# A change to a kernel

A Trainium2 kernel in Tile for eight cores. Each change is traced through the code before it is run; then its result is given, and at the end why.

## The inputs

From the reference program:

~~~python
D_MODEL = 1024
BATCH = 1
SEQ = 256
DEPTH = 1
ATTN_HEADS = 8
ATTN_WIDTH = D_MODEL // 2
ATTN_HEAD_DIM = ATTN_WIDTH // ATTN_HEADS
MLSTM_HEADS = 4
MLSTM_WIDTH = D_MODEL - ATTN_WIDTH
MLSTM_HEAD_DIM = MLSTM_WIDTH // MLSTM_HEADS
IN_COLS = 3 * ATTN_WIDTH + 2 * MLSTM_WIDTH
CONV_WIDTH = 4
MLSTM_CHUNK = 64
MOBA_BLOCK = 256
MOBA_TOPK = 3
MOBA_QCHUNK = 32
D_FF = ((8 * D_MODEL // 3 + 127) // 128) * 128
N_MOD = 9
EPS = 1e-6
kernel_name = 'hymba_moba_mlstm_macaron_adaln'
_first_inputs = setup_float32
_narrow_inputs = setup_float32
~~~

The reference program's inputs, by name, type and shape, before any split over the cores:

~~~text
x: bfloat16 [1, 256, 1024]
c: bfloat16 [1, 1024]
w_ada: bfloat16 [1, 1024, 9216]
b_ada: bfloat16 [1, 9216]
ffn1_norm: bfloat16 [1, 1024]
ffn1_w_gate: bfloat16 [1, 1024, 2816]
ffn1_w_up: bfloat16 [1, 1024, 2816]
ffn1_w_down: bfloat16 [1, 2816, 1024]
mix_norm: bfloat16 [1, 1024]
w_in: bfloat16 [1, 1024, 2560]
conv_w: bfloat16 [1, 4, 512]
conv_b: bfloat16 [1, 512]
w_q_m: bfloat16 [1, 4, 128, 128]
w_k_m: bfloat16 [1, 4, 128, 128]
w_v_m: bfloat16 [1, 4, 128, 128]
w_if: bfloat16 [1, 1536, 8]
b_if: bfloat16 [1, 8]
mlstm_norm: bfloat16 [1, 512]
mlstm_skip: bfloat16 [1, 512]
attn_norm: bfloat16 [1, 512]
w_out: bfloat16 [1, 1024, 1024]
ffn2_norm: bfloat16 [1, 1024]
ffn2_w_gate: bfloat16 [1, 1024, 2816]
ffn2_w_up: bfloat16 [1, 1024, 2816]
ffn2_w_down: bfloat16 [1, 2816, 1024]
final_norm: bfloat16 [1024]
~~~

## The kernel

This version passes the check below.

~~~python
import math
from concourse import bass, mybir
BF = mybir.dt.bfloat16
FH = mybir.dt.float16
F32 = mybir.dt.float32
I32 = mybir.dt.int32
AF = mybir.ActivationFunctionType
ALU = mybir.AluOpType
AX = mybir.AxisListType
ET = mybir.EngineType
ALL = ("core_a", "core_b", "hbm")
HEAD = ("core_a", "core_b")
EPS = 1e-6
PIECES = ((0, 4), (4, 6), (6, 8))
def input_shard_spec():
    return {
        "x": (None, ALL, None),
        "c": (None, ALL),
        "w_ada": (None, ALL, None),
        "ffn1_w_gate": (None, None, ALL),
        "ffn1_w_up": (None, None, ALL),
        "ffn1_w_down": (None, ALL, None),
        "ffn2_w_gate": (None, None, ALL),
        "ffn2_w_up": (None, None, ALL),
        "ffn2_w_down": (None, ALL, None),
        "conv_w": (None, None, HEAD),
        "conv_b": (None, HEAD),
        "w_q_m": (None, HEAD, None, None),
        "w_k_m": (None, HEAD, None, None),
        "w_v_m": (None, HEAD, None, None),
        "w_if": (None, HEAD, None),
        "mlstm_norm": (None, HEAD),
        "mlstm_skip": (None, HEAD),
    }
def kernel(tc, ins, outs):
    nc = tc.nc
    G = [list(range(8))]
    V, S, PE, GP, SP = nc.vector, nc.scalar, nc.tensor, nc.gpsimd, nc.sync
    def after(dma, ev):
        tc.add_manual_dep(dma.ins, ev.ins.name, mybir.DependencyInfo(mybir.DependencyClass.Sync, mybir.DependencyReason.DATA), reason="load order")
    with (
        tc.sbuf_pool(name="sb", bufs=1) as sb,
        tc.psum_pool(name="pa", bufs=8) as pa,
    ):
        def ps(name):
            return pa.tile([128, 512], F32, name=name, tag="a")
        def pst(name, dt=BF):
            return pa.tile([128, 1024], dt, name=name, tag="a")
        def T(name, shape, dt=F32):
            return sb.tile(list(shape), dt, name=name)
        ag1 = T("ag1", [128, 8, 16])
        ag2 = T("ag2", [128, 8, 8])
        ag3 = T("ag3", [128, 8, 16])
        ag4 = T("ag4", [128, 8, 32])
        h1a = [T(f"h1{h}", [128, 8, 128], FH) for h in "ab"]
        r1 = [T(f"r1{i}", [128, 8, 32 * (b - a)], BF) for i, (a, b) in enumerate(PIECES)]
        h2a = [T(f"h2{h}", [128, 8, 128], FH) for h in "ab"]
        gr = T("gr", [128, 8, 4])
        mixar = T("mixar", [128, 4, 32], BF)
        mixmr = T("mixmr", [128, 8, 32], BF)
        h3a = [T(f"h3{h}", [128, 8, 128], BF) for h in "ab"]
        r2 = [T(f"r2{i}", [128, 8, 32 * (b - a)], BF) for i, (a, b) in enumerate(PIECES)]
        yall = [T(f"yall{h}", [32, 8, 256], BF) for h in "abcd"]
        shared = [ag1, ag2, ag3, ag4, *h1a, *r1, *h2a, gr, mixar, mixmr, *h3a, *r2, *yall]
        ct = T("ct", [128, 1], BF)
        ada = T("ada", [128, 9216], BF)
        rows = T("rows", [80, 128], BF)
        wg1, wu1, wg2, wu2 = (T(n, [128, 8, 352], BF) for n in ("wg1", "wu1", "wg2", "wu2"))
        wd1, wd2 = (T(n, [128, 3, 1024], BF) for n in ("wd1", "wd2"))
        win = T("win", [128, 8, 448], BF)
        woa = T("woa", [128, 4, 1024], BF)
        wom = T("wom", [128, 4, 1024], BF)
        xown = T("xown", [32, 1024], BF)
        wqkv = T("wqkv", [128, 3, 128], BF)
        rows2 = T("rows2", [31, 128], BF)
        an = T("an", [128, 4], BF)
        wif = T("wif", [128, 3, 8], BF)
        bif = T("bif", [1, 8], BF)
        with (
            tc.collective(replica_groups=G, shared_outs=[t[:] for t in shared], sems=len(shared)) as cc,
            tc.manual_schedule(engines={ET.PE, ET.Activation, ET.DVE, ET.Pool, ET.SP}),
        ):
            sems = dict(zip([id(t) for t in shared], cc.sems))
            def exchange(dst, src, repeat=None, rearrange=None, sizes=None):
                kw = dict(repeat=repeat) if repeat else dict(rearrange=rearrange)
                s = sems[id(dst)]
                n = cc.remote_dma_broadcast_einops(dst[:], src, remote_sem=s, sizes=sizes, **kw)
                cc.wait_inc(s, n, acquire=[dst[:]])
            def allgather(dst, src):
                exchange(dst, src, repeat="R p f -> S p R f")
            def alltoall(dst, src):
                exchange(dst, src, rearrange="R p S f -> S p R f")
            wa = ins["w_ada"][0]
            def ld(dst, src, ev=None, eng=SP):
                d = eng.dma_start(out=dst, in_=src)
                if ev is not None:
                    after(d, ev)
                return d
            def kp(src):
                return src.rearrange("(k p) f -> p k f", p=128)
            def ld_ada(c0, c1, ev=None):
                ld(ada[:, c0 * 128:c1 * 128], wa[:, c0 * 128:c1 * 128], ev)
            def ld_down(dst, src, ev=None):
                ld(dst[:, 0:2, :], kp(src[0][0:256, :]), ev)
                ld(dst[0:96, 2, :], src[0][256:352, :], ev)
            S.preload_act_table_set("natural_log_exp_and_others")
            ld_ada(0, 16)
            ld(ct[:], ins["c"][0].rearrange("(p o) -> p o", o=1), eng=S)
            ld(xown[:], ins["x"][0])
            ld(rows[0:72, :], ins["b_ada"][0].rearrange("(r f) -> r f", f=128), eng=S)
            ld(rows[72:80, :], ins["ffn1_norm"][0].rearrange("(r f) -> r f", f=128), eng=S)
            wgs, wus = kp(ins["ffn1_w_gate"][0]), kp(ins["ffn1_w_up"][0])
            ld(wg1[:, 0:4], wgs[:, 0:4])
            ld(wif[:], ins["w_if"][0].rearrange("(w p) g -> p w g", p=128))
            ld(wu1[:, 0:2], wus[:, 0:2])
            ident = T("ident", [128, 128], BF)
            identh = T("identh", [128, 128], FH)
            identf = T("identf", [128, 128])
            onesb = T("onesb", [128, 128], BF)
            onesf = T("onesf", [128, 256])
            tri = T("tri", [128, 256])
            ntri = T("ntri", [128, 256])
            mask = T("mask", [128, 256], BF)
            maskT = T("maskT", [128, 384], BF)
            xm = T("xm", [128, 260], FH)
            nonesb = T("nonesb", [1, 128], BF)
            trib = T("trib", [128, 256], BF)
            ntrib = T("ntrib", [128, 256], BF)
            vm = T("vm", [128, 2, 129], BF)
            zrow = T("zrow", [1, 256])
            epst = T("epst", [128, 1])
            lneps = T("lneps", [128, 1])
            dummy = T("dummy", [128, 256], BF)
            V.memset(dummy[:], 0.0)
            GP.memset(ident[:], 0.0)
            GP.affine_select(ident[:], ident[:], pattern=[[1, 128]], compare_op=ALU.not_equal, fill=1.0, base=0, channel_multiplier=-1)
            V.memset(epst[:], EPS)
            V.memset(lneps[:], math.log(EPS))
            V.memset(onesb[:], 1.0)
            V.memset(onesf[:], 1.0)
            V.memset(mask[:], 0.0)
            V.memset(maskT[:], 0.0)
            V.memset(xm[:, 0:4], 0.0)
            V.memset(vm[:, :, 128:129], 1.0)
            V.memset(zrow[:], 0.0)
            V.memset(nonesb[:], -1.0)
            V.memset(ntri[:], -1.0)
            GP.affine_select(tri[:], onesf[:], pattern=[[1, 256]], compare_op=ALU.is_ge, fill=0.0, base=0, channel_multiplier=-1)
            GP.affine_select(ntri[:], ntri[:], pattern=[[1, 256]], compare_op=ALU.is_ge, fill=0.0, base=0, channel_multiplier=-1)
            GP.affine_select(mask[:, 128:256], mask[:, 128:256], pattern=[[-1, 128]], compare_op=ALU.is_ge, fill=-1e30, base=0, channel_multiplier=1)
            GP.affine_select(maskT[:, 0:128], maskT[:, 0:128], pattern=[[1, 128]], compare_op=ALU.is_ge, fill=-1e30, base=0, channel_multiplier=-1)
            GP.affine_select(maskT[:, 256:384], maskT[:, 256:384], pattern=[[1, 128]], compare_op=ALU.is_ge, fill=-1e30, base=0, channel_multiplier=-1)
            V.tensor_copy(identh[:], ident[:])
            V.tensor_copy(identf[:], ident[:])
            V.tensor_copy(trib[:], tri[:])
            V.tensor_copy(ntrib[:], ntri[:])
            def warm(n):
                p = ps("warm")
                for _ in range(n):
                    PE.matmul(p[:, 0:256], lhsT=dummy[:, 0:128], rhs=dummy[:], start=True, stop=True)
            def rsqrt(nm, src, scale, shape):
                x, y = T(nm + "x", shape), T(nm + "y", shape)
                S.activation(x[:], src, AF.Ln, scale=scale, bias=epst[0:shape[0], :])
                S.activation(y[:], x[:], AF.Exp, scale=-0.5)
                return y
            mods = T("mods", [128, 72])
            cons = T("cons", [128, 80])
            def ada_mm(c0, c1, nm, copy):
                p = ps(nm + "p")
                n = c1 - c0
                for j in range(n):
                    PE.matmul(p[:, j:j + 1], lhsT=ada[:, (c0 + j) * 128:(c0 + j + 1) * 128], rhs=ct[:], start=True, stop=True)
                snd = T(nm + "s", [128, n])
                return copy(snd[:], p[:, 0:n]), snd
            def ada_piece(c0, c1, dst, nm, copy):
                e, snd = ada_mm(c0, c1, nm, copy)
                allgather(dst, snd[:])
                return e
            def ada_sum(c0, c1, src, nm):
                t = T(nm + "t", [128, c1 - c0])
                V.tensor_reduce(t[:], src[:].rearrange("p r c -> p c r"), axis=AX.X, op=ALU.add)
                V.tensor_tensor(mods[:, c0:c1], t[:], cons[:, c0:c1], ALU.add)
            def norm_scale(nm, sc_col, norm):
                t = T(nm, [128, 8])
                V.scalar_tensor_tensor(t[:], in0=mods[:, sc_col:sc_col + 8], scalar=1.0, in1=norm, op0=ALU.add, op1=ALU.mult)
                return t
            ss = T("ss", [32, 2])
            junk = T("junk", [32, 1024], BF)
            warm(12)
            S.activation(junk[:, 0:384], xown[:, 0:384], AF.Square, accum_out=ss[:, 0:1])
            V.scalar_tensor_tensor(junk[:, 384:1024], in0=xown[:, 384:1024], scalar=1.0, in1=xown[:, 384:1024], op0=ALU.mult, op1=ALU.mult, accum_out=ss[:, 1:2])
            ev1, ad1s = ada_mm(0, 16, "ad1", S.copy)
            allgather(ag1, ad1s[:])
            ld(wg1[:, 4:8], wgs[:, 4:8], ev1)
            for j, n in enumerate(("w_q_m", "w_k_m", "w_v_m")):
                ld(wqkv[:, j, :], ins[n][0, 0])
            ld(wu1[:, 2:4], wus[:, 2:4])
            V.tensor_tensor(ss[:, 0:1], ss[:, 0:1], ss[:, 1:2], ALU.add)
            rst = rsqrt("n1", ss[:, 0:1], 1.0 / 1024, [32, 1])
            S.preload_act_table_set("silu_and_others")
            warm(4)
            tpc = pst("consT")
            PE.transpose(tpc[:, 0:80], rows[:], ident[0:80, 0:80])
            V.tensor_copy(cons[:], tpc[:, 0:80])
            dg1 = T("dg1", [32, 32], FH)
            V.tensor_scalar(dg1[:], identh[0:32, 0:32], rst[:, 0:1], None, op0=ALU.mult)
            warm(4)
            xT = [ps("xTa"), ps("xTb")]
            for k in range(8):
                PE.matmul(xT[(k // 2) % 2][:, k * 32:(k + 1) * 32], lhsT=xown[:, k * 128:(k + 1) * 128], rhs=dg1[:], start=True, stop=True)
            warm(9)
            ada_sum(0, 16, ag1, "ad1")
            A1 = norm_scale("A1", 8, cons[:, 72:80])
            for h in range(2):
                o = T(f"n1h{h}", [128, 128], FH)
                for k in range(4 * h, 4 * h + 4):
                    src = xT[(k // 2) % 2][:, k * 32:(k + 1) * 32]
                    dst = o[:, (k % 4) * 32:(k % 4) * 32 + 32]
                    if k % 4 < 2:
                        V.tensor_scalar(dst, src, A1[:, k:k + 1], mods[:, k:k + 1], op0=ALU.mult, op1=ALU.add)
                    else:
                        evh = S.activation(dst, src, AF.Identity, scale=A1[:, k:k + 1], bias=mods[:, k:k + 1])
                allgather(h1a[h], o[:])
            ld(wu1[:, 4:8], wus[:, 4:8], evh)
            ld_ada(16, 24, evh)
            ld_down(wd1, ins["ffn1_w_down"], evh)
            def chunk(t, k):
                return t[k // 4][:, :, (k % 4) * 32:(k % 4) * 32 + 32]
            FT = ((0, 128), (128, 128), (256, 96))
            def ffn(nm, rhs, wg, wu, wd, gcol, recv, mid=None, post=None):
                act = T(nm + "act", [128, 3, 256], BF)
                sg = T(nm + "sg", [128, 3, 256])
                hg = T(nm + "hg", [128, 8])
                pg = [ps(nm + "pg") for _ in FT]
                for i, (f0, fs) in enumerate(FT):
                    for k in range(4):
                        PE.matmul(pg[i][0:fs, 0:256], lhsT=wg[:, k, f0:f0 + fs], rhs=rhs(k), start=k == 0, stop=False)
                for i, (f0, fs) in enumerate(FT):
                    for k in range(4, 8):
                        PE.matmul(pg[i][0:fs, 0:256], lhsT=wg[:, k, f0:f0 + fs], rhs=rhs(k), start=False, stop=k == 7)
                    S.activation(sg[0:fs, i, :], pg[i][0:fs, 0:256], AF.Silu)
                S.preload_act_table_set("natural_log_exp_and_others")
                for i, (f0, fs) in enumerate(FT):
                    pu = ps(nm + "pu")
                    for k in range(8):
                        PE.matmul(pu[0:fs, 0:256], lhsT=wu[:, k, f0:f0 + fs], rhs=rhs(k), start=k == 0, stop=k == 7)
                    V.tensor_tensor(act[0:fs, i, :], sg[0:fs, i, :], pu[0:fs, 0:256], ALU.mult)
                    if i == 0 and mid:
                        mid()
                    if i == 1:
                        if post:
                            post()
                        V.tensor_scalar(hg[:], mods[:, gcol:gcol + 8], 1.0, 0.5, op0=ALU.add, op1=ALU.mult)
                part = [T(f"{nm}part{i}", [128, 8, 32 * (b - a)], BF) for i, (a, b) in enumerate(PIECES)]
                pd = {}
                def down(d, i):
                    f0, fs = FT[i]
                    if d not in pd:
                        pd[d] = ps(nm + "pd")
                    PE.matmul(pd[d][:, 0:256], lhsT=wd[0:fs, i, d * 128:(d + 1) * 128], rhs=act[0:fs, i, :], start=i == 0, stop=i == 2)
                for i in range(2):
                    for d in range(3):
                        down(d, i)
                for d in range(3):
                    down(d, 2)
                for q, (a, b) in enumerate(PIECES):
                    for d in range(a, b):
                        if d >= 3:
                            for i in range(3):
                                down(d, i)
                        o = part[q][:, :, (d - a) * 32:(d - a) * 32 + 32]
                        pv = pd[d][:, 0:256].rearrange("p (s t) -> p s t", s=8)
                        if d % 2:
                            e = V.tensor_scalar(o, pv, hg[:, d:d + 1], None, op0=ALU.mult)
                        else:
                            e = S.activation(o, pv, AF.Copy, scale=hg[:, d:d + 1])
                    alltoall(recv[q], part[q][:])
                return e
            def recv_sum(p, recv):
                for r in range(8):
                    PE.matmul(p, lhsT=ident[:], rhs=recv[:, r, :], start=False, stop=r == 7, skip_group_check=True)
            def b3(ap, n=4):
                return ap.unsqueeze(2).to_broadcast([128, n, 32])
            def r3(t):
                return t[:].unsqueeze(1).to_broadcast([128, 4, 32])
            def k3(ap):
                return ap.rearrange("p (k t) -> p k t", t=32)
            class Norm:
                def __init__(self, nm):
                    self.nm = nm
                    self.sq = T(nm + "sq", [128, 256], BF)
                    self.u = [T(f"{nm}u{h}", [128, 128]) for h in "ab"]
                    self.p = ps(nm + "ss")
                def square(self, src, a, b):
                    S.activation(self.sq[:, a * 32:b * 32], src, AF.Square)
                def sum(self, a, b):
                    for k in range(a, b):
                        PE.matmul(self.p[:, 0:32], lhsT=onesb[:], rhs=self.sq[:, k * 32:(k + 1) * 32], start=k == 0, stop=k == 7)
                def scale(self, src, A, a, b):
                    c = (a % 4) * 32
                    V.tensor_tensor(k3(self.u[a // 4][:, c:c + 32 * (b - a)]), k3(src), b3(A[:, a:b], b - a), ALU.mult)
                def finish(self):
                    self.r = rsqrt(self.nm, self.p[:, 0:32], 1.0 / 1024, [128, 32])
            def norm_send(n, dst, dt, sh=None):
                n.finish()
                S.preload_act_table_set("silu_and_others")
                for h in range(2):
                    o = T(f"{n.nm}h{h}", [128, 128], dt)
                    e = V.tensor_tensor(k3(o[:] if sh is None else n.u[h][:]), k3(n.u[h][:]), r3(n.r), ALU.mult)
                    if sh is not None:
                        e = V.tensor_tensor(k3(o[:]), k3(n.u[h][:]), b3(mods[:, sh + 4 * h:sh + 4 * h + 4]), ALU.add)
                    allgather(dst[h], o[:])
                return e
            vec = T("vec", [128, 31])
            diag = T("diag", [128, 4, 128], BF)
            wT = T("wT", [128, 3, 128], BF)
            wif16 = T("wif16", [128, 3, 16], BF)
            b16 = T("b16", [1, 16], BF)
            wgate = T("wgate", [128, 32], BF)
            bgate = T("bgate", [128, 16])
            w16 = wif16[:].rearrange("p w (h d g) -> p w h d g", h=4, d=2)
            wv8 = wif[:].rearrange("p w (g h) -> p w h g", g=2)
            bi16 = b16[:].rearrange("p (h d g) -> p h d g", h=4, d=2)
            bi8 = bif[:].rearrange("p (g h) -> p h g", g=2)
            pid = SP.partition_id()
            wi = kp(ins["w_in"][0])
            def ld_win(c0, n, off, ev=None):
                ld(win[:, :, c0:c0 + n], wi[:, :, bass.ds(off, n)], ev)
            ld(bif[:], ins["b_if"][0:1, :], evh, eng=GP)
            ld(rows2[0:4, :], ins["conv_w"][0], eng=GP)
            ld(rows2[4:5, :], ins["conv_b"][0:1, :], eng=GP)
            ld(rows2[5:6, :], ins["mlstm_skip"][0:1, :], eng=GP)
            ld(rows2[6:7, :], ins["mlstm_norm"][0:1, :], eng=GP)
            for i, n in enumerate(("mix_norm", "ffn2_norm")):
                ld(rows2[7 + 8 * i:15 + 8 * i, :], ins[n][0].rearrange("(r f) -> r f", f=128), eng=GP)
            ld(rows2[23:31, :], ins["final_norm"].rearrange("(r f) -> r f", f=128), eng=GP)
            ld(an[:], ins["attn_norm"][0].rearrange("(q c) -> q c", c=4), eng=GP)
            def f1_mid():
                ev = ada_piece(16, 24, ag2, "ad2", V.tensor_copy)
                ld_ada(24, 40, ev)
                ld_win(0, 128, 1536 + (pid // 2) * 128)
                ld_win(128, 64, pid * 64)
            def f1_post():
                ada_sum(16, 24, ag2, "ad2")
            ev2 = ffn("f1", lambda k: chunk(h1a, k), wg1, wu1, wd1, 16, r1, mid=f1_mid, post=f1_post)
            ld_win(192, 64, 1024 + pid * 64, ev2)
            ld_win(320, 128, 2048 + (pid // 2) * 128, ev2)
            ada_piece(24, 40, ag3, "ad3", V.tensor_copy)
            tp, tp2 = pst("prep"), pst("prep2")
            PE.transpose(tp2[:, 0:31], rows2[:], ident[0:31, 0:31])
            V.tensor_copy(vec[:], tp2[:, 0:31])
            for d in range(2):
                for w in range(3):
                    V.tensor_copy(w16[:, w, :, d, :], wv8[:, w])
                V.tensor_scalar(bi16[:, :, d, :], bi8, 0.25, None, op0=ALU.mult)
            ada_sum(24, 40, ag3, "ad3")
            A2 = norm_scale("A2", 32, vec[:, 7:15])
            sh2, bsh = T("sh2", [128, 8], FH), T("bsh", [128, 3])
            V.tensor_copy(sh2[:], mods[:, 24:32])
            x1 = T("x1", [128, 256])
            x1p = [ps(f"f1pr{q}")[:, 0:32 * (b - a)] for q, (a, b) in enumerate(PIECES)]
            n2 = Norm("n2")
            for q, (a, b) in enumerate(PIECES):
                for k in range(a, b):
                    PE.matmul(x1p[q][:, (k - a) * 32:(k - a) * 32 + 32], lhsT=xown[:, k * 128:(k + 1) * 128], rhs=ident[0:32, 0:32], start=k == a, stop=False, skip_group_check=True)
            for q, (a, b) in enumerate(PIECES):
                recv_sum(x1p[q], r1[q])
                n2.square(x1p[q], a, b)
                n2.scale(x1p[q], A2, a, b)
                if q == 1:
                    for j in range(3):
                        PE.transpose(tp[:, j * 128:(j + 1) * 128], wqkv[:, j, :], ident[:])
                    S.copy(wT[:].rearrange("p a b -> p (a b)"), tp[:, 0:384])
                if q:
                    n2.sum(*PIECES[q - 1])
            n2.sum(*PIECES[-1])
            ev3 = norm_send(n2, h2a, FH)
            ld_win(256, 64, 512 + pid * 64, ev3)
            ld(woa[:], ins["w_out"][0][0:512, :].rearrange("(q c) f -> q c f", c=4), ev3)
            pw = ps("pwc")
            def shift_bias(j, c0):
                for k in range(8):
                    PE.matmul(pw[:, 48 + j:49 + j], lhsT=win[:, k, c0:c0 + 128], rhs=sh2[:, k:k + 1], start=k == 0, stop=k == 7)
            PE.matmul(pw[:, 0:16], lhsT=wT[:, 0, :], rhs=wif16[:, 0, :], start=True, stop=False)
            PE.matmul(pw[:, 0:16], lhsT=wT[:, 1, :], rhs=wif16[:, 1, :], start=False, stop=True)
            PE.matmul(pw[:, 16:32], lhsT=wT[:, 2, :], rhs=wif16[:, 2, :], start=True, stop=True)
            PE.matmul(pw[:, 32:48], lhsT=onesb[0:1, :], rhs=b16[:], start=True, stop=True)
            shift_bias(0, 0)
            warm(9)
            shift_bias(1, 128)
            warm(6)
            S.copy(wgate[:], pw[:, 0:32])
            S.copy(bsh[:, 0:2], pw[:, 48:50])
            S.copy(bgate[:], pw[:, 32:48])
            for q, (a, b) in enumerate(PIECES):
                S.copy(x1[:, a * 32:b * 32], x1p[q])
            for j in range(4):
                V.tensor_scalar(diag[:, j, :], ident[:], vec[:, j:j + 1], None, op0=ALU.mult)
            def proj(p, c0, n, ks=range(8)):
                for k in ks:
                    PE.matmul(p[0:n, 0:256], lhsT=win[:, k, c0:c0 + n], rhs=chunk(h2a, k), start=k == 0, stop=k == 7)
            p_x, p_z, p_c, p_g, p_qv = (ps(n) for n in ("p_x", "p_z", "p_c", "p_g", "p_qv"))
            proj(p_x, 0, 128, range(0, 4))
            proj(p_z, 320, 128, range(0, 2))
            proj(p_x, 0, 128, range(4, 8))
            shift_bias(2, 320)
            S.copy(bsh[:, 2:3], pw[:, 50:51])
            V.tensor_scalar(xm[:, 4:260], p_x[:, 0:256], bsh[:, 0:1], None, op0=ALU.add)
            proj(p_z, 320, 128, range(2, 6))
            proj(p_qv, 128, 128, range(0, 3))
            for j in range(4):
                PE.matmul(p_c[:, 0:256], lhsT=diag[:, j, :], rhs=xm[:, 1 + j:257 + j], start=j == 0, stop=j == 3)
            proj(p_z, 320, 128, range(6, 8))
            xc = T("xc", [128, 256], BF)
            S.activation(xc[:], p_c[:, 0:256], AF.Silu, bias=vec[:, 4:5])
            zs = T("zs", [128, 256])
            S.activation(zs[:], p_z[:, 0:256], AF.Silu, bias=bsh[:, 2:3])
            S.preload_act_table_set("natural_log_exp_and_others")
            for t in range(2):
                PE.matmul(p_g[:, t * 16:(t + 1) * 16], lhsT=xm[:, 4 + t * 128:132 + t * 128], rhs=wgate[:, 16:32], start=t == 0, stop=False, skip_group_check=True)
            proj(p_qv, 128, 128, range(3, 7))
            for t in range(2):
                PE.matmul(p_g[:, t * 16:(t + 1) * 16], lhsT=xc[:, t * 128:(t + 1) * 128], rhs=wgate[:, 0:16], start=False, stop=t == 1, skip_group_check=True)
            gs = T("gs", [128, 8, 4])
            ev4 = V.tensor_tensor(gs[:].rearrange("p s (t g) -> p t s g", t=2), p_g[:, 0:32].rearrange("p (t s g) -> p t s g", t=2, s=8), bgate[:].rearrange("p (s g) -> p s g", g=2).unsqueeze(1).to_broadcast([128, 2, 8, 2]), ALU.add)
            alltoall(gr, gs[:])
            ld_ada(40, 72, ev4)
            ld(wom[:], kp(ins["w_out"][0][512:1024, :]), ev4)
            proj(p_qv, 128, 128, range(7, 8))
            qv = T("qv", [128, 256], BF)
            V.tensor_scalar(qv[:], p_qv[:, 0:256], bsh[:, 1:2], None, op0=ALU.add)
            p_k, p_m, p_vm, p_W = ps("p_k"), ps("p_m"), ps("p_vm"), ps("p_W")
            proj(p_k, 256, 64)
            kT = T("kT", [64, 256], BF)
            PE.matmul(p_m[:, 0:256], lhsT=wqkv[:, 0, :], rhs=xc[:], start=True, stop=True)
            PE.matmul(p_m[:, 256:512], lhsT=wqkv[:, 1, :], rhs=xc[:], start=True, stop=True)
            for t in range(2):
                PE.matmul(p_vm[:, t * 128:(t + 1) * 128], lhsT=xm[:, 4 + t * 128:132 + t * 128], rhs=wqkv[:, 2, :], start=True, stop=True)
            PE.matmul(p_W[:, 0:384], lhsT=ident[:], rhs=maskT[:], start=True, stop=False, skip_group_check=True)
            zn, zsn = T("zn", [128, 256], BF), T("zsn", [128, 256], BF)
            GP.tensor_scalar(zsn[:], zs[:], vec[:, 6:7], None, op0=ALU.mult)
            GP.tensor_scalar(zn[:], xc[:], vec[:, 5:6], None, op0=ALU.mult)
            GP.tensor_tensor(zn[:], zn[:], zs[:], ALU.mult)
            g4 = T("g4", [128, 2, 2])
            ab, el, acol = (T(n, [128, 2]) for n in ("ab", "el", "acol"))
            mnh, mnl, elh, ell, ih = (T(n, [128, 2], FH) for n in ("mnh", "mnl", "elh", "ell", "ih"))
            V.tensor_reduce(g4[:].rearrange("p a b -> p (a b)"), gr[:].rearrange("p (r d) f -> p d f r", d=2)[:, 0], axis=AX.X, op=ALU.add)
            fcol, icol = g4[:, :, 1], g4[:, :, 0]
            S.activation(ab[:], fcol, AF.Abs)
            S.activation(ab[:], ab[:], AF.Exp, scale=-1.0)
            S.activation(elh[:], ab[:], AF.Ln, bias=1.0)
            S.activation(el[:], ab[:], AF.Ln, bias=1.0)
            V.tensor_scalar(mnh[:], fcol, 0.0, None, op0=ALU.min)
            V.tensor_copy(ih[:], icol)
            V.tensor_copy(kT[:], p_k[0:64, 0:256])
            V.scalar_tensor_tensor(mnl[:], in0=fcol, scalar=0.0, in1=mnh[:], op0=ALU.min, op1=ALU.subtract)
            qm, km = T("qm", [128, 256], BF), T("km", [128, 256], BF)
            S.activation(km[:], p_m[:, 256:512], AF.Copy, scale=128.0 ** -0.5)
            S.copy(qm[:], p_m[:, 0:256])
            V.tensor_copy(vm[:, :, 0:128], p_vm[:, 0:256].rearrange("p (a b) -> p a b", a=2))
            tz = pst("zsT")
            zsT = T("zsT", [128, 2, 128], BF)
            p_r, p_F = ps("p_r"), ps("p_F")
            p_s = [ps("p_s0"), ps("p_s1")]
            def row(lhsT, rhs, start, stop):
                PE.matmul(p_r[0:1, 0:256], lhsT=lhsT[:, 0:1], rhs=rhs[:, 0:256], start=start, stop=False, skip_group_check=True)
                PE.matmul(p_r[0:1, 128:256], lhsT=lhsT[:, 1:2], rhs=rhs[:, 0:128], start=False, stop=stop, skip_group_check=True)
            def col(m, rhs, start, stop):
                PE.matmul(p_F[:, 0:2], lhsT=m[:, 0:128], rhs=rhs[:], start=start, stop=False, skip_group_check=True)
                PE.matmul(p_F[:, 1:2], lhsT=m[:, 128:256], rhs=rhs[:, 0:1], start=False, stop=stop, skip_group_check=True)
            def score(t):
                n = 128 * (t + 1)
                PE.matmul(p_s[t][:, 0:n], lhsT=ident[:], rhs=mask[:, 256 - n:256], start=True, stop=False)
                PE.matmul(p_s[t][:, 0:n], lhsT=qv[0:64, t * 128:(t + 1) * 128], rhs=kT[:, 0:n], start=False, stop=True)
            mx, rsum = T("mx", [128, 2]), T("rsum", [128, 2])
            prob = T("prob", [128, 2, 256], BF)
            def row_max(t):
                V.tensor_reduce(mx[:, t:t + 1], p_s[t][:, 0:128 * (t + 1)], axis=AX.X, op=ALU.max)
                V.tensor_scalar(mx[:, t:t + 1], mx[:, t:t + 1], -0.125, None, op0=ALU.mult)
            def softmax_exp(t):
                n = 128 * (t + 1)
                S.activation(prob[:, t, 0:n], p_s[t][:, 0:n], AF.Exp, scale=0.125, bias=mx[:, t:t + 1], accum_out=rsum[:, t:t + 1])
            dgr = T("dgr", [128, 2, 128], FH)
            def softmax_scale(t, eng):
                V.reciprocal(rsum[:, t:t + 1], rsum[:, t:t + 1])
                eng.tensor_scalar(dgr[:, t, :], identh[:], rsum[:, t:t + 1], None, op0=ALU.mult)
            row(mnh, ntrib, True, False)
            for t in range(2):
                PE.matmul(p_r[0:1, t * 128:t * 128 + 128], lhsT=ih[:, t:t + 1], rhs=ident[:], start=False, stop=False, skip_group_check=True)
            row(elh, trib, False, True)
            score(0)
            V.tensor_tensor(ell[:], el[:], elh[:], ALU.subtract)
            col(trib, mnh, True, False)
            col(trib, mnl, False, False)
            col(ntrib, elh, False, False)
            col(ntrib, ell, False, True)
            score(1)
            mrow = T("mrow", [1, 256], BF)
            V.tensor_tensor_scan(mrow[:], p_r[0:1, 0:256], zrow[:], 0.0, ALU.max, ALU.max)
            V.tensor_tensor(acol[:], icol, p_F[:, 0:2], ALU.subtract)
            row_max(0)
            row_max(1)
            tv = pst("vT")
            p_ms = ps("p_ms")
            PE.matmul(p_W[:, 0:256], lhsT=nonesb[:], rhs=mrow[:], start=False, stop=False, skip_group_check=True)
            PE.matmul(p_W[:, 256:384], lhsT=nonesb[:], rhs=mrow[:, 128:256], start=False, stop=True, skip_group_check=True)
            for t in range(2):
                PE.matmul(p_F[:, t:t + 1], lhsT=mrow[:, t * 128:t * 128 + 128], rhs=onesb[0:1, 0:1], start=False, stop=True, skip_group_check=True)
            PE.matmul(p_ms[:, 0:256], lhsT=km[:, 0:128], rhs=qm[:], start=True, stop=True)
            PE.matmul(p_ms[:, 256:384], lhsT=km[:, 128:256], rhs=qm[:, 128:256], start=True, stop=True)
            for t in range(2):
                PE.transpose(tv[:, t * 64:(t + 1) * 64], qv[64:128, t * 128:(t + 1) * 128], ident[64:128, 64:128])
            for t in range(2):
                PE.transpose(tz[:, t * 128:(t + 1) * 128], zsn[:, t * 128:(t + 1) * 128], ident[:])
            v = T("v", [128, 2, 64], BF)
            W, em2 = T("W", [128, 384]), T("em2", [128, 2])
            S.activation(W[:, 0:256], p_W[:, 0:256], AF.Exp, bias=acol[:, 0:1])
            softmax_exp(0)
            S.activation(W[:, 256:384], p_W[:, 256:384], AF.Exp, bias=acol[:, 1:2])
            softmax_exp(1)
            S.activation(em2[:], p_F[:, 0:2], AF.Exp, scale=-2.0, bias=lneps[:])
            sT = T("sT", [128, 384], BF)
            V.tensor_tensor(sT[:, 0:256], p_ms[:, 0:256], W[:, 0:256], ALU.mult)
            V.tensor_copy(zsT[:].rearrange("p a b -> p (a b)"), tz[:, 0:256])
            softmax_scale(0, GP)
            V.tensor_tensor(sT[:, 256:384], p_ms[:, 256:384], W[:, 256:384], ALU.mult)
            p_n = [ps("p_n0"), ps("p_n1")]
            PE.matmul(p_n[0][:, 0:129], lhsT=sT[:, 0:128], rhs=vm[:, 0, :], start=True, stop=True)
            PE.matmul(p_n[1][:, 0:129], lhsT=sT[:, 128:256], rhs=vm[:, 0, :], start=True, stop=False)
            PE.matmul(p_n[1][:, 0:129], lhsT=sT[:, 256:384], rhs=vm[:, 1, :], start=False, stop=True)
            p_ad = ps("ad4p")
            st6, mv, d2, dsq = T("st6", [128, 2, 6]), T("mv", [128, 2, 2]), T("d2", [128, 2]), T("dsq", [128, 2])
            def ad4(a, b):
                for j in range(a, b):
                    PE.matmul(p_ad[:, j:j + 1], lhsT=ada[:, (40 + j) * 128:(41 + j) * 128], rhs=ct[:], start=True, stop=True)
            ad4(0, 20)
            V.bn_stats(st6[:, 0, :], p_n[0][:, 0:128])
            V.tensor_copy(v[:].rearrange("p a b -> p (a b)"), tv[:, 0:128])
            softmax_scale(1, V)
            tpp = ps("probT")
            PE.matmul(tpp[:, 0:128], lhsT=prob[:, 0, 0:128], rhs=dgr[:, 0, :], start=True, stop=True)
            PE.matmul(tpp[:, 128:256], lhsT=prob[:, 1, 0:128], rhs=dgr[:, 1, :], start=True, stop=True)
            PE.matmul(tpp[:, 256:384], lhsT=prob[:, 1, 128:256], rhs=dgr[:, 1, :], start=True, stop=True)
            ad4(20, 32)
            for t in range(2):
                S.activation(dsq[:, t:t + 1], p_n[t][:, 128:129], AF.Square, scale=EPS ** 0.5)
            V.bn_stats(st6[:, 1, :], p_n[1][:, 0:128])
            for t in range(2):
                V.bn_aggr(mv[:, t, :], st6[:, t, :])
            for t in range(2):
                V.scalar_tensor_tensor(d2[:, t:t + 1], in0=dsq[:, t:t + 1], scalar=em2[:, t:t + 1], in1=mv[:, t, 1:2], op0=ALU.max, op1=ALU.add)
            prT = T("prT", [128, 384], BF)
            S.copy(prT[:], tpp[:, 0:384])
            ad4s = T("ad4s", [128, 32])
            S.copy(ad4s[:], p_ad[:, 0:32])
            allgather(ag4, ad4s[:])
            lnl, rl = T("lnl", [128, 2]), T("rl", [128, 2])
            S.activation(lnl[:], d2[:], AF.Ln)
            S.activation(rl[:], lnl[:], AF.Exp, scale=-0.5)
            nz = T("nz", [128, 2, 128])
            for t in range(2):
                V.scalar_tensor_tensor(nz[:, t, :], in0=p_n[t][:, 0:128], scalar=mv[:, t, 0:1], in1=zsT[:, t, :], op0=ALU.subtract, op1=ALU.mult)
            p_o = ps("p_o")
            PE.matmul(p_o[0:64, 0:256], lhsT=v[:, 0, :], rhs=prT[:, 0:256], start=True, stop=False)
            PE.matmul(p_o[0:64, 128:256], lhsT=v[:, 1, :], rhs=prT[:, 256:384], start=False, stop=True)
            hn = T("hn", [128, 2, 128], BF)
            mixa, mixm = T("mixa", [64, 256], BF), T("mixm", [128, 256], BF)
            S.copy(mixa[:], p_o[0:64, 0:256])
            exchange(mixar, mixa[:].rearrange("p (s t) -> p s t", s=8), rearrange="R (p c) S f -> S (R p) c f", sizes=dict(c=4))
            tpn = [ps("hnT0"), ps("hnT1")]
            for t in range(2):
                PE.matmul(tpn[t][:, 0:128], lhsT=ident[:], rhs=zn[:, t * 128:t * 128 + 128], start=True, stop=False)
            for t in range(2):
                V.tensor_scalar(hn[:, t, :], nz[:, t, :], rl[:, t:t + 1], None, op0=ALU.mult)
            for t in range(2):
                PE.matmul(tpn[t][:, 0:128], lhsT=hn[:, t, :], rhs=ident[:], start=False, stop=True)
            V.tensor_copy(mixm[:, 0:128], tpn[0][:, 0:128])
            ev5 = S.copy(mixm[:, 128:256], tpn[1][:, 0:128])
            alltoall(mixmr, mixm[:].rearrange("p (s t) -> p s t", s=8))
            ld(wg2[:], kp(ins["ffn2_w_gate"][0]), ev5)
            ld(wu2[:], kp(ins["ffn2_w_up"][0]), ev5)
            oan = T("oan", [128, 4, 32], BF)
            sqa = T("sqa", [128, 128], BF)
            V.tensor_tensor(oan[:], mixar[:], an[:].unsqueeze(2).to_broadcast([128, 4, 32]), ALU.mult)
            S.activation(k3(sqa[:]), mixar[:], AF.Square)
            ada_sum(40, 72, ag4, "ad4")
            g2p = T("g2p", [128, 8])
            V.tensor_scalar(g2p[:], mods[:, 40:48], 1.0, None, op0=ALU.add)
            A3 = norm_scale("A3", 56, vec[:, 15:23])
            p_a = ps("p_a")
            p_wa = [ps("p_wa0"), ps("p_wa1")]
            p_wm = [ps("p_wm0"), ps("p_wm1")]
            pre, x2 = T("pre", [128, 256]), T("x2", [128, 256])
            sl = [slice(0, 128), slice(128, 256)]
            def w_att(h):
                for d in range(4 * h, 4 * h + 4):
                    o = (d % 4) * 32
                    for c in range(4):
                        PE.matmul(p_wa[h][:, o:o + 32], lhsT=woa[:, c, d * 128:(d + 1) * 128], rhs=oan[:, c, :], start=c == 0, stop=c == 3)
            def w_mem(h):
                for d in range(4 * h, 4 * h + 4):
                    o = (d % 4) * 32
                    for r in range(4):
                        PE.matmul(p_wm[h][:, o:o + 32], lhsT=wom[:, r, d * 128:(d + 1) * 128], rhs=mixmr[:, 2 * r, :], start=r == 0, stop=r == 3)
            for c in range(4):
                PE.matmul(p_a[:, 0:32], lhsT=onesb[:], rhs=sqa[:, c * 32:(c + 1) * 32], start=c == 0, stop=c == 3)
            w_att(0)
            w_att(1)
            ra = rsqrt("na", p_a[:, 0:32], 1.0 / 512, [128, 32])
            for h in range(2):
                V.tensor_tensor(k3(pre[:, sl[h]]), k3(p_wa[h][:, 0:128]), r3(ra), ALU.mult)
            w_mem(0)
            w_mem(1)
            n3 = Norm("n3")
            for h in range(2):
                V.tensor_tensor(pre[:, sl[h]], p_wm[h][:, 0:128], pre[:, sl[h]], ALU.add)
            for h in range(2):
                V.tensor_tensor(k3(pre[:, sl[h]]), k3(pre[:, sl[h]]), b3(g2p[:, h * 4:h * 4 + 4]), ALU.mult)
            for h in range(2):
                V.tensor_tensor(x2[:, sl[h]], pre[:, sl[h]], x1[:, sl[h]], ALU.add)
                n3.square(x2[:, sl[h]], 4 * h, 4 * h + 4)
            warm(3)
            n3.sum(0, 4)
            warm(2)
            n3.sum(4, 8)
            for h in range(2):
                n3.scale(x2[:, sl[h]], A3, 4 * h, 4 * h + 4)
            ev7 = norm_send(n3, h3a, BF, 48)
            warm(11)
            ld_down(wd2, ins["ffn2_w_down"], ev7)
            ffn("f2", lambda k: chunk(h3a, k), wg2, wu2, wd2, 64, r2)
            sq = T("sq", [128, 256], BF)
            u = T("u", [128, 256], BF)
            p_t = ps("p_t")
            tp = [pst("yTa"), pst("yTb")]
            def fin_sum(a, b):
                for k in range(a, b):
                    PE.matmul(p_t[0:32, 0:1], lhsT=sq[:, k * 32:(k + 1) * 32], rhs=onesb[:, 0:1], start=k == 0, stop=k == 7)
            def fin_tr(a, b):
                for k in range(a, b):
                    PE.transpose(tp[k // 4][0:32, (k % 4) * 128:(k % 4) * 128 + 128], u[:, k * 32:(k + 1) * 32], ident[:])
            pf = [ps(f"f2p{q}") for q in range(len(PIECES))]
            for q, (a, b) in enumerate(PIECES):
                PE.matmul(pf[q][:, 0:32 * (b - a)], lhsT=identf[:], rhs=x2[:, a * 32:b * 32], start=True, stop=False, skip_group_check=True)
            for q, (a, b) in enumerate(PIECES):
                w = 32 * (b - a)
                sl = slice(a * 32, b * 32)
                p = pf[q]
                recv_sum(p[:, 0:w], r2[q])
                S.activation(sq[:, sl], p[:, 0:w], AF.Square)
                V.tensor_tensor(k3(u[:, sl]), k3(p[:, 0:w]), b3(vec[:, 23 + a:23 + b], b - a), ALU.mult)
                if q:
                    fin_sum(*PIECES[q - 1])
            fin_tr(*PIECES[0])
            fin_sum(*PIECES[-1])
            fin_tr(*PIECES[1])
            fin_tr(*PIECES[2])
            rf = rsqrt("nf", p_t[0:32, 0:1], 1.0 / 1024, [32, 1])
            yt = [T(f"yt{h}", [32, 256], BF) for h in range(4)]
            for h in (0, 2, 1, 3):
                src = tp[h // 2][0:32, (h % 2) * 256:(h % 2) * 256 + 256]
                if h < 2:
                    V.tensor_scalar(yt[h][:], src, rf[:, 0:1], None, op0=ALU.mult)
                else:
                    S.activation(yt[h][:], src, AF.Copy, scale=rf[:, 0:1])
                allgather(yall[h], yt[h][:])
            for h in (0, 2, 1, 3):
                SP.dma_start(out=outs[0][0][:, h * 256:(h + 1) * 256].rearrange("(r p) f -> p r f", p=32), in_=yall[h][:])
~~~

## The check

Each version is built for the chip and then run in the instruction-level simulator with its race detector on. The run must end, and the outputs must be finite and agree with the reference within bounds. A version can fail by a data race, a semaphore race, a deadlock, NaN or inf, wrong values, a read of memory that it has not written, or a refusal by the build. The simulator fills memory that was never written with NaN and refuses most reads of bytes that still belong to an earlier tile. Tile gives a tile its slot at its first write; tiles of one tag take their slots in the order in which the code first writes them, while other ready work may be reordered; a deadlock over slots is found when the kernel is built. The race detector takes semaphore waits and drains, with what follows from them, as order. Queue order serves between TensorE's matmuls and transposes, except in the row-tile case below; on another engine it does not order a compute instruction's write after an earlier compute instruction's read, whatever the distance. It also counts as data races, when nothing orders them, two engines on one PSUM bank and 32-partition quadrant, reads included; two matmuls from different row tiles of one tiling mode into one bank and quadrant; and two Pool instructions in which different Q7 cores both read or both write the same 16 partitions, the cores being counted from each operand's start partition. A wait on an engine's compute instruction covers its earlier compute instructions. Most reads of SBUF or PSUM bytes last written under another tensor's name are refused, padding included.

## Change 1, to the kernel above

~~~diff
--- before.py
+++ after.py
@@ -147,7 +147,7 @@
             V.memset(ntri[:], -1.0)
             GP.affine_select(tri[:], onesf[:], pattern=[[1, 256]], compare_op=ALU.is_ge, fill=0.0, base=0, channel_multiplier=-1)
             GP.affine_select(ntri[:], ntri[:], pattern=[[1, 256]], compare_op=ALU.is_ge, fill=0.0, base=0, channel_multiplier=-1)
-            GP.affine_select(mask[:, 128:256], mask[:, 128:256], pattern=[[-1, 128]], compare_op=ALU.is_ge, fill=-1e30, base=0, channel_multiplier=1)
+            GP.affine_select(mask[:, 128:256], mask[:, 128:256], pattern=[[-1, 128]], compare_op=ALU.is_ge, fill=1e30, base=0, channel_multiplier=1)
             GP.affine_select(maskT[:, 0:128], maskT[:, 0:128], pattern=[[1, 128]], compare_op=ALU.is_ge, fill=-1e30, base=0, channel_multiplier=-1)
             GP.affine_select(maskT[:, 256:384], maskT[:, 256:384], pattern=[[1, 128]], compare_op=ALU.is_ge, fill=-1e30, base=0, channel_multiplier=-1)
             V.tensor_copy(identh[:], ident[:])
@@ -197,7 +197,6 @@
             ld(wu1[:, 2:4], wus[:, 2:4])
             V.tensor_tensor(ss[:, 0:1], ss[:, 0:1], ss[:, 1:2], ALU.add)
             rst = rsqrt("n1", ss[:, 0:1], 1.0 / 1024, [32, 1])
-            S.preload_act_table_set("silu_and_others")
             warm(4)
             tpc = pst("consT")
             PE.transpose(tpc[:, 0:80], rows[:], ident[0:80, 0:80])
@@ -221,6 +220,7 @@
                     else:
                         evh = S.activation(dst, src, AF.Identity, scale=A1[:, k:k + 1], bias=mods[:, k:k + 1])
                 allgather(h1a[h], o[:])
+            S.preload_act_table_set("silu_and_others")
             ld(wu1[:, 4:8], wus[:, 4:8], evh)
             ld_ada(16, 24, evh)
             ld_down(wd1, ins["ffn1_w_down"], evh)
@@ -335,11 +335,11 @@
                 ld(rows2[7 + 8 * i:15 + 8 * i, :], ins[n][0].rearrange("(r f) -> r f", f=128), eng=GP)
             ld(rows2[23:31, :], ins["final_norm"].rearrange("(r f) -> r f", f=128), eng=GP)
             ld(an[:], ins["attn_norm"][0].rearrange("(q c) -> q c", c=4), eng=GP)
+            ld_win(128, 64, pid * 64)
             def f1_mid():
                 ev = ada_piece(16, 24, ag2, "ad2", V.tensor_copy)
                 ld_ada(24, 40, ev)
                 ld_win(0, 128, 1536 + (pid // 2) * 128)
-                ld_win(128, 64, pid * 64)
             def f1_post():
                 ada_sum(16, 24, ag2, "ad2")
             ev2 = ffn("f1", lambda k: chunk(h1a, k), wg1, wu1, wd1, 16, r1, mid=f1_mid, post=f1_post)
@@ -388,7 +388,7 @@
             shift_bias(0, 0)
             warm(9)
             shift_bias(1, 128)
-            warm(6)
+            warm(5)
             S.copy(wgate[:], pw[:, 0:32])
             S.copy(bsh[:, 0:2], pw[:, 48:50])
             S.copy(bgate[:], pw[:, 32:48])
@@ -407,7 +407,7 @@
             S.copy(bsh[:, 2:3], pw[:, 50:51])
             V.tensor_scalar(xm[:, 4:260], p_x[:, 0:256], bsh[:, 0:1], None, op0=ALU.add)
             proj(p_z, 320, 128, range(2, 6))
-            proj(p_qv, 128, 128, range(0, 3))
+            proj(p_qv, 128, 128, range(0, 2))
             for j in range(4):
                 PE.matmul(p_c[:, 0:256], lhsT=diag[:, j, :], rhs=xm[:, 1 + j:257 + j], start=j == 0, stop=j == 3)
             proj(p_z, 320, 128, range(6, 8))
@@ -418,7 +418,7 @@
             S.preload_act_table_set("natural_log_exp_and_others")
             for t in range(2):
                 PE.matmul(p_g[:, t * 16:(t + 1) * 16], lhsT=xm[:, 4 + t * 128:132 + t * 128], rhs=wgate[:, 16:32], start=t == 0, stop=False, skip_group_check=True)
-            proj(p_qv, 128, 128, range(3, 7))
+            proj(p_qv, 128, 128, range(2, 6))
             for t in range(2):
                 PE.matmul(p_g[:, t * 16:(t + 1) * 16], lhsT=xc[:, t * 128:(t + 1) * 128], rhs=wgate[:, 0:16], start=False, stop=t == 1, skip_group_check=True)
             gs = T("gs", [128, 8, 4])
@@ -426,7 +426,7 @@
             alltoall(gr, gs[:])
             ld_ada(40, 72, ev4)
             ld(wom[:], kp(ins["w_out"][0][512:1024, :]), ev4)
-            proj(p_qv, 128, 128, range(7, 8))
+            proj(p_qv, 128, 128, range(6, 8))
             qv = T("qv", [128, 256], BF)
             V.tensor_scalar(qv[:], p_qv[:, 0:256], bsh[:, 1:2], None, op0=ALU.add)
             p_k, p_m, p_vm, p_W = ps("p_k"), ps("p_m"), ps("p_vm"), ps("p_W")
@@ -434,9 +434,6 @@
             kT = T("kT", [64, 256], BF)
             PE.matmul(p_m[:, 0:256], lhsT=wqkv[:, 0, :], rhs=xc[:], start=True, stop=True)
             PE.matmul(p_m[:, 256:512], lhsT=wqkv[:, 1, :], rhs=xc[:], start=True, stop=True)
-            for t in range(2):
-                PE.matmul(p_vm[:, t * 128:(t + 1) * 128], lhsT=xm[:, 4 + t * 128:132 + t * 128], rhs=wqkv[:, 2, :], start=True, stop=True)
-            PE.matmul(p_W[:, 0:384], lhsT=ident[:], rhs=maskT[:], start=True, stop=False, skip_group_check=True)
             zn, zsn = T("zn", [128, 256], BF), T("zsn", [128, 256], BF)
             GP.tensor_scalar(zsn[:], zs[:], vec[:, 6:7], None, op0=ALU.mult)
             GP.tensor_scalar(zn[:], xc[:], vec[:, 5:6], None, op0=ALU.mult)
@@ -452,12 +449,11 @@
             S.activation(el[:], ab[:], AF.Ln, bias=1.0)
             V.tensor_scalar(mnh[:], fcol, 0.0, None, op0=ALU.min)
             V.tensor_copy(ih[:], icol)
-            V.tensor_copy(kT[:], p_k[0:64, 0:256])
+            V.tensor_scalar(kT[:], p_k[0:64, 0:256], -0.125, None, op0=ALU.mult)
             V.scalar_tensor_tensor(mnl[:], in0=fcol, scalar=0.0, in1=mnh[:], op0=ALU.min, op1=ALU.subtract)
             qm, km = T("qm", [128, 256], BF), T("km", [128, 256], BF)
             S.activation(km[:], p_m[:, 256:512], AF.Copy, scale=128.0 ** -0.5)
             S.copy(qm[:], p_m[:, 0:256])
-            V.tensor_copy(vm[:, :, 0:128], p_vm[:, 0:256].rearrange("p (a b) -> p a b", a=2))
             tz = pst("zsT")
             zsT = T("zsT", [128, 2, 128], BF)
             p_r, p_F = ps("p_r"), ps("p_F")
@@ -475,39 +471,38 @@
             mx, rsum = T("mx", [128, 2]), T("rsum", [128, 2])
             prob = T("prob", [128, 2, 256], BF)
             def row_max(t):
-                V.tensor_reduce(mx[:, t:t + 1], p_s[t][:, 0:128 * (t + 1)], axis=AX.X, op=ALU.max)
-                V.tensor_scalar(mx[:, t:t + 1], mx[:, t:t + 1], -0.125, None, op0=ALU.mult)
+                V.tensor_reduce(mx[:, t:t + 1], p_s[t][:, 0:128 * (t + 1)], axis=AX.X, op=ALU.min)
             def softmax_exp(t):
                 n = 128 * (t + 1)
-                S.activation(prob[:, t, 0:n], p_s[t][:, 0:n], AF.Exp, scale=0.125, bias=mx[:, t:t + 1], accum_out=rsum[:, t:t + 1])
+                S.activation(prob[:, t, 0:n], p_s[t][:, 0:n], AF.Exp, scale=-1.0, bias=mx[:, t:t + 1], accum_out=rsum[:, t:t + 1])
             dgr = T("dgr", [128, 2, 128], FH)
-            def softmax_scale(t, eng):
-                V.reciprocal(rsum[:, t:t + 1], rsum[:, t:t + 1])
-                eng.tensor_scalar(dgr[:, t, :], identh[:], rsum[:, t:t + 1], None, op0=ALU.mult)
             row(mnh, ntrib, True, False)
             for t in range(2):
                 PE.matmul(p_r[0:1, t * 128:t * 128 + 128], lhsT=ih[:, t:t + 1], rhs=ident[:], start=False, stop=False, skip_group_check=True)
             row(elh, trib, False, True)
+            for t in range(2):
+                PE.matmul(p_vm[:, t * 128:(t + 1) * 128], lhsT=xm[:, 4 + t * 128:132 + t * 128], rhs=wqkv[:, 2, :], start=True, stop=True)
+            PE.matmul(p_W[:, 0:384], lhsT=ident[:], rhs=maskT[:], start=True, stop=False, skip_group_check=True)
             score(0)
             V.tensor_tensor(ell[:], el[:], elh[:], ALU.subtract)
             col(trib, mnh, True, False)
             col(trib, mnl, False, False)
             col(ntrib, elh, False, False)
             col(ntrib, ell, False, True)
-            score(1)
             mrow = T("mrow", [1, 256], BF)
             V.tensor_tensor_scan(mrow[:], p_r[0:1, 0:256], zrow[:], 0.0, ALU.max, ALU.max)
             V.tensor_tensor(acol[:], icol, p_F[:, 0:2], ALU.subtract)
             row_max(0)
-            row_max(1)
+            V.tensor_copy(vm[:, :, 0:128], p_vm[:, 0:256].rearrange("p (a b) -> p a b", a=2))
             tv = pst("vT")
             p_ms = ps("p_ms")
             PE.matmul(p_W[:, 0:256], lhsT=nonesb[:], rhs=mrow[:], start=False, stop=False, skip_group_check=True)
             PE.matmul(p_W[:, 256:384], lhsT=nonesb[:], rhs=mrow[:, 128:256], start=False, stop=True, skip_group_check=True)
-            for t in range(2):
-                PE.matmul(p_F[:, t:t + 1], lhsT=mrow[:, t * 128:t * 128 + 128], rhs=onesb[0:1, 0:1], start=False, stop=True, skip_group_check=True)
             PE.matmul(p_ms[:, 0:256], lhsT=km[:, 0:128], rhs=qm[:], start=True, stop=True)
             PE.matmul(p_ms[:, 256:384], lhsT=km[:, 128:256], rhs=qm[:, 128:256], start=True, stop=True)
+            score(1)
+            for t in range(2):
+                PE.matmul(p_F[:, t:t + 1], lhsT=mrow[:, t * 128:t * 128 + 128], rhs=onesb[0:1, 0:1], start=False, stop=True, skip_group_check=True)
             for t in range(2):
                 PE.transpose(tv[:, t * 64:(t + 1) * 64], qv[64:128, t * 128:(t + 1) * 128], ident[64:128, 64:128])
             for t in range(2):
@@ -515,15 +510,17 @@
             v = T("v", [128, 2, 64], BF)
             W, em2 = T("W", [128, 384]), T("em2", [128, 2])
             S.activation(W[:, 0:256], p_W[:, 0:256], AF.Exp, bias=acol[:, 0:1])
+            S.activation(W[:, 256:384], p_W[:, 256:384], AF.Exp, bias=acol[:, 1:2])
             softmax_exp(0)
-            S.activation(W[:, 256:384], p_W[:, 256:384], AF.Exp, bias=acol[:, 1:2])
+            sT = T("sT", [128, 384], BF)
+            V.tensor_tensor(sT[:, 0:256], p_ms[:, 0:256], W[:, 0:256], ALU.mult)
+            V.tensor_tensor(sT[:, 256:384], p_ms[:, 256:384], W[:, 256:384], ALU.mult)
+            row_max(1)
             softmax_exp(1)
             S.activation(em2[:], p_F[:, 0:2], AF.Exp, scale=-2.0, bias=lneps[:])
-            sT = T("sT", [128, 384], BF)
-            V.tensor_tensor(sT[:, 0:256], p_ms[:, 0:256], W[:, 0:256], ALU.mult)
             V.tensor_copy(zsT[:].rearrange("p a b -> p (a b)"), tz[:, 0:256])
-            softmax_scale(0, GP)
-            V.tensor_tensor(sT[:, 256:384], p_ms[:, 256:384], W[:, 256:384], ALU.mult)
+            V.reciprocal(rsum[:, 0:1], rsum[:, 0:1])
+            GP.tensor_scalar(dgr[:, 0, :], identh[:], rsum[:, 0:1], None, op0=ALU.mult)
             p_n = [ps("p_n0"), ps("p_n1")]
             PE.matmul(p_n[0][:, 0:129], lhsT=sT[:, 0:128], rhs=vm[:, 0, :], start=True, stop=True)
             PE.matmul(p_n[1][:, 0:129], lhsT=sT[:, 128:256], rhs=vm[:, 0, :], start=True, stop=False)
@@ -536,7 +533,9 @@
             ad4(0, 20)
             V.bn_stats(st6[:, 0, :], p_n[0][:, 0:128])
             V.tensor_copy(v[:].rearrange("p a b -> p (a b)"), tv[:, 0:128])
-            softmax_scale(1, V)
+            V.reciprocal(rsum[:, 1:2], rsum[:, 1:2])
+            V.bn_stats(st6[:, 1, :], p_n[1][:, 0:128])
+            V.tensor_scalar(dgr[:, 1, :], identh[:], rsum[:, 1:2], None, op0=ALU.mult)
             tpp = ps("probT")
             PE.matmul(tpp[:, 0:128], lhsT=prob[:, 0, 0:128], rhs=dgr[:, 0, :], start=True, stop=True)
             PE.matmul(tpp[:, 128:256], lhsT=prob[:, 1, 0:128], rhs=dgr[:, 1, :], start=True, stop=True)
@@ -544,7 +543,6 @@
             ad4(20, 32)
             for t in range(2):
                 S.activation(dsq[:, t:t + 1], p_n[t][:, 128:129], AF.Square, scale=EPS ** 0.5)
-            V.bn_stats(st6[:, 1, :], p_n[1][:, 0:128])
             for t in range(2):
                 V.bn_aggr(mv[:, t, :], st6[:, t, :])
             for t in range(2):
@@ -612,21 +610,26 @@
             w_mem(0)
             w_mem(1)
             n3 = Norm("n3")
-            for h in range(2):
+            def x2_sum(h):
                 V.tensor_tensor(pre[:, sl[h]], p_wm[h][:, 0:128], pre[:, sl[h]], ALU.add)
-            for h in range(2):
+            def x2_gate(h):
                 V.tensor_tensor(k3(pre[:, sl[h]]), k3(pre[:, sl[h]]), b3(g2p[:, h * 4:h * 4 + 4]), ALU.mult)
-            for h in range(2):
+            def x2_res(h):
                 V.tensor_tensor(x2[:, sl[h]], pre[:, sl[h]], x1[:, sl[h]], ALU.add)
                 n3.square(x2[:, sl[h]], 4 * h, 4 * h + 4)
-            warm(3)
+            x2_sum(0)
+            x2_gate(0)
+            x2_sum(1)
+            x2_res(0)
+            x2_gate(1)
+            n3.scale(x2[:, sl[0]], A3, 0, 4)
+            x2_res(1)
+            n3.scale(x2[:, sl[1]], A3, 4, 8)
+            warm(6)
             n3.sum(0, 4)
-            warm(2)
             n3.sum(4, 8)
-            for h in range(2):
-                n3.scale(x2[:, sl[h]], A3, 4 * h, 4 * h + 4)
             ev7 = norm_send(n3, h3a, BF, 48)
-            warm(11)
+            warm(12)
             ld_down(wd2, ins["ffn2_w_down"], ev7)
             ffn("f2", lambda k: chunk(h3a, k), wg2, wu2, wd2, 64, r2)
             sq = T("sq", [128, 256], BF)
~~~

### Trace

1. The hunks, in order:
   - `mask` fill changes from -1e30 to +1e30.
   - The `silu_and_others` preload moves below the h1 activations.
   - `ld_win(128, 64, pid * 64)` moves ahead of `ffn("f1")`.
   - `warm(6)` becomes `warm(5)`.
   - `p_qv` splits go from 0-3, 3-7, 7-8 to 0-2, 2-6, 6-8.
   - The `p_vm` and `p_W` first matmuls move after `row(elh, ...)`.
   - `kT` is scaled by -0.125.
   - The `vm` copy moves after `row_max(0)`.
   - `row_max` becomes a min without the scaling, and `softmax_exp` takes scale -1.0.
   - `softmax_scale` is inlined.
   - `score(1)` and `row_max(1)` move later, the second W exp earlier, and the `p_F` rewrite after `score(1)`.
   - `bn_stats` of `p_n[1]` moves earlier.
   - The x2 section is interleaved, and its warm calls change.

2. Softmax sign. With s = -0.125·q·k + mask, where masked entries are +1e30, `op=ALU.min` gives mx = min(s) = -max(0.125·q·k) over the allowed entries. `AF.Exp, scale=-1.0, bias=mx` gives exp(0.125·q·k - max). A masked entry gives exp(-1e30 + mx) = 0. The factor -0.125 is a power of two, so the bf16 rounding of `kT` keeps its relative error. Is any old sign left behind? `mask` is read only in `score`, as `mask[:, 256-n:256]`: n=128 takes the triangle, n=256 takes zeros and then the triangle. `kT` is read only in `score`. `maskT` keeps -1e30 for the mLSTM side, whose exp has a positive scale. All three sign changes agree. +1e30 is finite in bf16 and fp32, and the identity matmul multiplies it only by 0 or 1.

3. Operands. `V.tensor_scalar(kT[:], p_k[0:64, 0:256], -0.125, ...)` has one PSUM input and an SBUF output, which is legal on that engine. The min reduce reads one PSUM tensor along the free axis into `mx`, fp32.

4. Act tables. The Identity activations now run while the ln/exp set is loaded. The Trainium skill (ScalarE: Activation LUTs) states that cheap functions sit in every set as filler and that the compiler back end places a load where one is needed. The first Silu, in `ffn`, still follows the moved preload.

5. `ld_win` early. `pid` is assigned above the new place, and `win` columns 128:192 have no earlier reader or writer. The other loads take 0:128, 192:256, 256:320 and 320:448, so every column is still loaded once. No event is waited on by this load that a later instruction sets, so SP cannot block on it.

6. `p_qv`: k = 0,1, then 2..5, then 6,7. Start falls at k=0 and stop at k=7, each k once. Its bank is its own, so the intervening groups do not clear its bits.

7. PSUM slots, tag "a", 8 buffers. New first-write order: p_x 1, p_z 2, p_qv 3, p_c 4, p_g 5, p_k 6, p_m 7, p_r 8, p_vm 9, p_W 10, p_s0 11, p_F 12, p_ms 13, p_s1 14, tv 15, tz 16, p_n0 17, p_n1 18, p_ad 19, tpp 20, p_o 21, hnT0 22, hnT1 23. If the slots passed on in this order, would any tile n need the release of n-8 that hangs on a later PE instruction?
   - p_vm needs p_x, read for `xm`, which is done.
   - p_ms needs p_g, read for `gs`, which is done.
   - p_s1 needs p_k, read for `kT`, earlier on V than the scan.
   - tv needs p_m, read by the `km` and `qm` copies.
   - tz needs p_r, read by the scan.
   - p_n0 needs p_vm. Its `vm` copy follows `row_max(0)`, which needs only `score(0)`.
   - p_n1 needs p_W, read by the two W exps.
   - In that order p_ad would need p_s0; tpp would need p_F, whose last reader is `em2`; p_o would need p_ms; hnT0 would need p_s1.
   Every wait points to work fed by PE instructions already issued.

8. Is there a cycle across engines? On V the order is scan, `acol`, `row_max(0)`, `vm`, both `sT`, `row_max(1)`, `zsT`, reciprocal. `sT` needs W, which needs `acol` and the completed `p_W`, and it needs `p_ms`. `row_max(1)` needs `score(1)`. PE issues p_W, p_ms, score(1), the p_F rewrite, tv and tz in that order before p_n. On S, both W exps come first, then `softmax_exp(0)`, `softmax_exp(1)`, `em2`. `softmax_exp(1)` waits for V's `row_max(1)`, and no V instruction before that waits for it. No cycle forms.

9. `p_F` rewrite: `acol` reads F before `mrow` is added, in trace order. The rewrite is still traced after `acol`, so Tile's tracking holds it back. The matmuls keep start=False with bits already set, so they add to F; `em2` reads the sum.

10. Bank sharing. `p_n[1]` is now read by `bn_stats` before S's `dsq`. Two engines on one bank would collide, as the Trainium skill's PSUM page says, but both are accesses to one tile and Tile serializes same-bank pairs. The `tv` transposes from rows 64-127 share their bank with no other live tile.

11. Inlined scaling: reciprocal 0 follows `softmax_exp(0)`, and Pool writes `dgr[:, 0]`. Reciprocal 1 follows `softmax_exp(1)`, and V writes `dgr[:, 1]`. `tpp` reads both after. `bn_stats` between the last two touches only `st6` and `p_n[1]`, which PE filled before `p_ad`.

12. x2 section. Half 0 runs sum, gate, res, scale; half 1 the same, interleaved. `n3.scale(x2[:, sl[0]], A3, 0, 4)` fills `u[0]` columns 0:128; the call with 4, 8 fills `u[1]`, with A3[:, 4:8]. Each follows its own `x2_res`. `sl` is rebound to a single slice only in the final loop, after these closures have run. `n3.sum` reads `sq` after both squares are traced. Dropping one warm tile shifts the slots: p_a 1, p_wa 2-3, p_wm 4-5, warm 6, n3 7, warm 8, then pg 9-11 wait on p_a and p_wa, all read by then.

13. Forecast. The riskiest change is the late `score(1)`/`row_max(1)` with the reordered slots; step 7's chain, with p_s1 taking the slot freed by the `kT` read, closes it. The sign change closes algebraically. No fault was found, and a pass is expected.

Verdict before the run: it passes the check (chance of passing: 88 in 100).

### Result

The version passed the check.

## Why change 1 passed

A near version read memory that it had not written, or went out of bounds:

~~~text
concourse.bass_interp.WorkerFailure: Worker process crashed during simulation: 2 (exit code 1), 3 (exit code 1), 4 (exit code 1), 5 (exit code 1), 6 (exit code 1), 7 (exit code 1), 8 (exit code 1)
Worker 2 raised RuntimeError: Attempt to read data for sbuf tensor mx_735 (id: 124) accessed memory that's uninitialized
(The other workers' errors are in this exception's `raised`, and on stderr.)
~~~

From that version to this one (the hunks that bear on the fault; 3 others are left out):

~~~diff
--- before.py
+++ after.py
@@ -514,13 +513,13 @@
             S.activation(W[:, 256:384], p_W[:, 256:384], AF.Exp, bias=acol[:, 1:2])
             softmax_exp(0)
+            sT = T("sT", [128, 384], BF)
+            V.tensor_tensor(sT[:, 0:256], p_ms[:, 0:256], W[:, 0:256], ALU.mult)
+            V.tensor_tensor(sT[:, 256:384], p_ms[:, 256:384], W[:, 256:384], ALU.mult)
+            row_max(1)
             softmax_exp(1)
             S.activation(em2[:], p_F[:, 0:2], AF.Exp, scale=-2.0, bias=lneps[:])
-            sT = T("sT", [128, 384], BF)
-            V.tensor_tensor(sT[:, 0:256], p_ms[:, 0:256], W[:, 0:256], ALU.mult)
-            row_max(1)
             V.tensor_copy(zsT[:].rearrange("p a b -> p (a b)"), tz[:, 0:256])
             V.reciprocal(rsum[:, 0:1], rsum[:, 0:1])
             GP.tensor_scalar(dgr[:, 0, :], identh[:], rsum[:, 0:1], None, op0=ALU.mult)
-            V.tensor_tensor(sT[:, 256:384], p_ms[:, 256:384], W[:, 256:384], ALU.mult)
             p_n = [ps("p_n0"), ps("p_n1")]
             PE.matmul(p_n[0][:, 0:129], lhsT=sT[:, 0:128], rhs=vm[:, 0, :], start=True, stop=True)
~~~

The easiest place to break was the late maximum of the second score tile. `softmax_exp(1)` takes `bias=mx[:, t:t + 1]`, and only `row_max(1)` writes `mx[:, 1:2]`. The change moves `row_max(1)` from beside `row_max(0)` to a point after both `sT` products. What keeps it right is that `row_max(1)` still stands one line above `softmax_exp(1)`, so Tile sees a writer before the reader and makes ScalarE wait for VectorE.

The near version had `softmax_exp(1)` first and `row_max(1)` below it, after the first `sT` product. The read then had no earlier writer to wait for: a dependency is formed from accesses already traced, so the later write could only be ordered after the read. The message names the tensor, `mx_735`, as "uninitialized"; it does not name the instruction or column, but the printed lines put `softmax_exp(1)`, which reads column 1, above `row_max(1)`, the only writer of that column. `mx[:, 0:1]` is written by `row_max(0)` earlier in this version, and no printed line of the near version moves that.

The rule is the check's, that a read of unwritten memory is refused, and the code's line order decides the case. The 3 hunks left out are not printed, so whether the sign hunks also differ is not shown; the sign hunks change values, not which of the two lines stands first. In this version they agree among themselves: mask +1e30, `kT` times -0.125, `op=ALU.min`, `scale=-1.0`.

The trace in hindsight. The forecast was right. Step 8 decided it, with `softmax_exp(1)` waiting "for V's `row_max(1)`"; it listed the order per engine and looked for a cycle, but did not set the two lines' program order down as a first-write check on `mx`, which was the near version's fault. Step 13 came close by naming the late `row_max(1)` as riskiest, though it closed that by slots. Step 2 and the first-write order of step 7 recount correctly. The pass settles the slot order and the sign algebra for this simulator run; a chip was not run.

To carry over. When a reduction is moved later among interleaved softmax tiles, check for each column of its result that the writing line still stands before the activation that takes it as bias, since a reader placed first has no writer to wait for.
